# A change to a kernel

A Trainium2 kernel in Tile. Each change is traced through the code before it is run; then its result is given, and at the end why.

## The inputs

From the reference program:

~~~python
D_MODEL = 1024
BATCH = 1
SEQ = 1024
DEPTH = 2
CTX_LEN = 256
GRID_W = 64
N_MIXERS = 4
MLP_HIDDEN = 4 * D_MODEL
N_MOD = 6
NORM_EPS = 1e-6
NEG_INF = -1e30
ATTN_HEADS = 16
ATTN_KV_HEADS = 4
ATTN_GROUP = ATTN_HEADS // ATTN_KV_HEADS
HEAD_DIM = D_MODEL // ATTN_HEADS
WINDOW = 128
ATTN_BLOCK = 128
ROPE_BASE = 10000.0
ROPE_AXIS_DIM = HEAD_DIM // 2
ROPE_FREQS = ROPE_AXIS_DIM // 2
GLA_HEADS = 4
GLA_KEY_DIM = D_MODEL // 2
GLA_VAL_DIM = D_MODEL
GLA_DK = GLA_KEY_DIM // GLA_HEADS
GLA_DV = GLA_VAL_DIM // GLA_HEADS
GLA_GATE_RANK = 16
GLA_TAU = 16.0
SCAN_CHUNK = 64
RWKV_HEAD_SIZE = 64
RWKV_HEADS = D_MODEL // RWKV_HEAD_SIZE
RWKV_DECAY_RANK = 64
RWKV_AAA_RANK = 64
RWKV_GATE_RANK = 128
RWKV_LN_EPS = 64e-5
L2_EPS = 1e-12
HGRN_EXPAND = 128
HGRN_HEADS = D_MODEL // HGRN_EXPAND
HGRN_FORGET_DIM = HGRN_HEADS * HGRN_EXPAND
HGRN_IN_DIM = D_MODEL // HGRN_HEADS
N_ATTN_LAYERS = (DEPTH + 3) // N_MIXERS
N_GLA_LAYERS = (DEPTH + 2) // N_MIXERS
~~~

The reference program's inputs, by name, type and shape:

~~~text
x: float32 [1, 1024, 1024]
c: float32 [1, 1024]
ctx: float32 [1, 256, 1024]
c_ctx: float32 [1024]
w_mod: float32 [2, 1024, 6144]
b_mod: float32 [2, 6144]
g_pre_mix: float32 [2, 1024]
g_post_mix: float32 [2, 1024]
g_pre_mlp: float32 [2, 1024]
g_post_mlp: float32 [2, 1024]
w_mlp_in: float32 [2, 1024, 4096]
w_mlp_out: float32 [2, 4096, 1024]
attn_w_qkv: float32 [1, 1024, 1536]
attn_w_o: float32 [1, 1024, 1024]
attn_sink: float32 [1, 16]
gla_w_in: float32 [1, 1024, 3072]
gla_w_gate_down: float32 [1, 2, 1024, 16]
gla_w_gate_up: float32 [1, 2, 16, 512]
gla_gate_bias: float32 [1, 2, 512]
gla_g_norm: float32 [1, 256]
gla_w_o: float32 [1, 1024, 1024]
rwkv_mix: float32 [0, 6, 1024]
rwkv_w_rkv: float32 [0, 3, 1024, 1024]
rwkv_w0: float32 [0, 2, 1024]
rwkv_w_down: float32 [0, 2, 1024, 64]
rwkv_w_up: float32 [0, 2, 64, 1024]
rwkv_a0: float32 [0, 2, 1024]
rwkv_a_down: float32 [0, 2, 1024, 64]
rwkv_a_up: float32 [0, 2, 64, 1024]
rwkv_g_down: float32 [0, 1024, 128]
rwkv_g_up: float32 [0, 128, 1024]
rwkv_k_k: float32 [0, 1024]
rwkv_k_a: float32 [0, 1024]
rwkv_r_k: float32 [0, 16, 64]
rwkv_ln_w: float32 [0, 1024]
rwkv_ln_b: float32 [0, 1024]
rwkv_w_o: float32 [0, 1024, 1024]
hgrn_w_in: float32 [0, 1024, 3072]
hgrn_w_f: float32 [0, 2, 1024, 1024]
hgrn_lb: float32 [2, 1024]
hgrn_g_norm: float32 [0, 128]
hgrn_w_o: float32 [0, 1024, 1024]
~~~

## The kernel

This version passes the check below. Parts that the changes do not touch are left out, as marked.

~~~python
import math
from contextlib import ExitStack
import numpy as np
import concourse.bass as bass
import concourse.tile as tile
from concourse import mybir
from concourse.masks import make_identity
F32 = mybir.dt.float32
F32R = mybir.dt.float32r
AF = mybir.ActivationFunctionType
ALU = mybir.AluOpType
PSUM = bass.MemoryType.PSUM
DRAM = bass.MemoryType.DRAM
P = 128
D = 1024
KT = D // P
SEQ = 1024
CTX = 256
NC_T = CTX // P
NL_T = SEQ // P
NT = NC_T + NL_T
HID = 4096
HEADS = 16
KVH = 4
HD = 64
GRID_W = 64
EPS = 1e-6
BIG = 1e30
GH = 4
DK = 128
DV = 256
RANK = 16
TAU = 16.0
SLOTS = 45
LAG_T = 3
LAG_O = 4
class Acts:
    def __init__(self, kb, groups):
        self.kb, self.groups = kb, groups
        self.at = {i: (g, n) for g, grp in enumerate(groups) for n, i in enumerate(grp)}
        self.slots = [None] * len(groups)
    def alloc(self, g):
        if self.slots[g] is None:
            w = P * len(self.groups[g])
            per = 1024 // w
            self.slots[g] = [
                [self.kb.u((P, per, w), F32R, f"a{part}") for _ in range(KT // per)] for part in "hl"
            ]
        return self.slots[g]
    def pieces(self, i):
        g, n = self.at[i]
        sl = self.alloc(g)
        per = KT // len(sl[0])
        ts = slice(P * n, P * (n + 1))
        return [(per * j, per * (j + 1), sl[0][j][:, :, ts], sl[1][j][:, :, ts]) for j in range(len(sl[0]))]
    def group(self, g, k):
        sl = self.slots[g]
        per = KT // len(sl[0])
        return tuple(sl[part][k // per][:, k % per, :] for part in range(2))
    def tile(self, i, k):
        g, n = self.at[i]
        return tuple(a[:, P * n : P * (n + 1)] for a in self.group(g, k))
class Weights:
    def __init__(self, one):
        self.one, self.got = one, []
    def load(self, n=1):
        for _ in range(min(n, KT - len(self.got))):
            self.got.append(self.one(len(self.got)))
    def __getitem__(self, k):
        self.load(k + 1 - len(self.got))
        return self.got[k]
class Backbone:
    def __init__(self, es, tc, t, out):
        self.tc, self.nc, self.t, self.out = tc, tc.nc, t, out
        self.n = 0
        self.cp = es.enter_context(tc.tile_pool(name="cp", bufs=1))
        self.sm = es.enter_context(tc.tile_pool(name="sm", bufs=4))
        self.up = es.enter_context(tc.tile_pool(name="up", bufs=SLOTS))
        self.hp = es.enter_context(tc.tile_pool(name="hp", bufs=6))
        self.pp = es.enter_context(tc.tile_pool(name="pp", bufs=1, space=PSUM))
        self.dp = es.enter_context(tc.tile_pool(name="dp", bufs=1, space=DRAM))
    def nm(self, s):
        self.n += 1
        return f"{s}_{self.n}"
    def u(self, shape=(P, 1024), dt=F32, s="u"):
        free = int(np.prod(shape[1:]))
        tl = self.up.tile([P, 1024], dt, tag="u", name=self.nm(s))
        if len(shape) == 3:
            return tl[:, :free].rearrange("p (a b) -> p a b", a=shape[1])
        return tl[:, :free]
    def half(self, s="h", dt=F32):
        return self.hp.tile([P, 512], dt, tag="half", name=self.nm(s))
    def small(self, w, s="sm"):
        return self.sm.tile([P, w], F32, tag=f"s{w}", name=self.nm(s), bufs=12 if w == 2 else 6)
    def const(self, shape, s, dt=F32, tag=None):
        return self.cp.tile(list(shape), dt, tag=tag or s, name=s)
    def ps2(self, s="s"):
        return self.pp.tile([P, 1024], F32, tag="s", name=self.nm(s), bufs=2)
    def ps1(self, s="b"):
        return self.pp.tile([P, 512], F32, tag="b", name=self.nm(s), bufs=4)
    def split(self, src, hi, lo):
        self.nc.scalar.copy(hi, src)
        self.nc.vector.tensor_tensor(lo, src, hi.bitcast(F32), op=ALU.subtract)
    def weight(self, srcs, s="w"):
        raw = self.u(s=s + "r")
        for sl, ap in srcs:
            dst = raw[sl] if not callable(sl) else sl(raw)
            self.nc.sync.dma_start(dst, ap)
        hi, lo = self.u(dt=F32R, s=s + "h"), self.u(dt=F32R, s=s + "l")
        self.split(raw, hi, lo)
        return hi, lo
    def mm3(self, out, a, b, start, stop):
        mm = self.nc.tensor.matmul
        mm(out, a[0], b[0], start=start, stop=False)
        mm(out, a[0], b[1], start=False, stop=False)
        mm(out, a[1], b[0], start=False, stop=stop)
    def rms(self, x, junk):
        ss = self.small(1, "ss")
        self.nc.scalar.activation(junk, x, AF.Square, accum_out=ss)
        return self.rstd(ss, 1, 1.0 / D)
    def rstd(self, ss, w, inv_n):
        nc = self.nc
        r = self.small(w, "rs")
        nc.gpsimd.tensor_scalar(r, ss, inv_n, EPS, ALU.mult, ALU.add)
        nc.gpsimd.tensor_tensor(r, r, self.mhalf[:, :w], op=ALU.pow)
        return r
    def consts(self):
        nc, t = self.nc, self.t
        nc.scalar.preload_act_table_set("natural_log_exp_and_others")
        self.ident = self.const([P, P], "ident")
        make_identity(nc, self.ident)
        self.mhalf = self.const([P, 4], "mhalf")
        nc.gpsimd.memset(self.mhalf, -0.5)
        crow = self.half("crow")[:16, :P]
        nc.sync.dma_start(crow[0:8, :], t["c"].rearrange("o (k p) -> (o k) p", p=P))
        nc.sync.dma_start(crow[8:16, :], t["c_ctx"].rearrange("(k p) -> k p", p=P))
        self.xs = [self.x_in(0), self.x_in(1)]
        rows = self.half("rows")[:40, :P]
        nc.sync.dma_start(rows[0:16, :], t["g_pre_mix"].rearrange("l (k p) -> (l k) p", p=P))
        brows = self.half("brows")[:96, :P]
        nc.sync.dma_start(brows, t["b_mod"].rearrange("l (k p) -> (l k) p", p=P))
        nc.sync.dma_start(rows[16:32, :], t["g_pre_mlp"].rearrange("l (k p) -> (l k) p", p=P))
        nc.sync.dma_start(rows[32:40, :], t["gla_gate_bias"].rearrange("o d (k p) -> (o d k) p", p=P))
        sg = self.half("sg")[:16, :P]
        nc.scalar.activation(sg, crow, AF.Exp, scale=-1.0)
        nc.vector.tensor_scalar(sg, sg, 1.0, None, ALU.add)
        nc.vector.reciprocal(sg, sg)
        nc.vector.tensor_mul(crow, crow, sg)
        pc = self.ps1()
        nc.tensor.transpose(pc[:, 0:16], crow, self.ident[:16, :16])
        nc.tensor.transpose(pc[:, 16:56], rows, self.ident[:40, :40])
        nc.tensor.transpose(pc[:, 56:152], brows, self.ident[:96, :96])
        self.cT = self.const([P, 2 * KT + 30], "cT")
        nc.gpsimd.memset(self.cT, 0.0)
        nc.vector.tensor_copy(
            self.cT[:, : 2 * KT].rearrange("p (k s) -> p k s", s=2), pc[:, 0:16].rearrange("p (s k) -> p k s", s=2)
        )
        self.cols = self.const([P, 40], "cols")
        nc.vector.tensor_copy(self.cols, pc[:, 16:56])
        self.bcol = self.const([P, 2, 48], "bcol")
        nc.vector.tensor_copy(self.bcol, pc[:, 56:152].rearrange("p (l c) -> p l c", l=2))
    def mod_start(self, l, g):
        nc, t = self.nc, self.t
        st = {"l": l, "g": g, "k": 0, "ps": self.ps1("mod")}
        if g:
            j0, key = ((0, "g_post_mix"), (2, "g_post_mlp"))[g - 1]
            for n, src in (("brow", t["b_mod"][l : l + 1, 2048 * g + 512 * j0 :]), ("gp", t[key][l : l + 1])):
                rows = self.half(n)
                nc.gpsimd.memset(rows, 0.0)
                for j in range(2):
                    r = 32 * (j0 + j)
                    one = src[:, 512 * j : 512 * (j + 1)]
                    nc.sync.dma_start(rows[r : r + 2, :], one.rearrange("o n -> (o n)").partition_broadcast(2))
                st[n] = rows
        return st
    def mod_step(self, st):
        nc = self.nc
        k, g, l = st["k"], st["g"], st["l"]
        wm = []
        for h in range(2):
            raw = self.u(s="wm")
            c0 = 2048 * g + 1024 * h
            nc.sync.dma_start(raw, self.t["w_mod"][l, P * k : P * (k + 1), c0 : c0 + 1024])
            wm.append(raw)
        for j in range(4):
            nc.tensor.matmul(
                st["ps"][32 * j : 32 * (j + 1), :],
                self.cT[:, 2 * k : 2 * k + 32],
                wm[j // 2][:, 512 * (j % 2) : 512 * (j % 2 + 1)],
                start=(k == 0),
                stop=(k == KT - 1),
                tile_position=(0, 32 * j),
            )
        st["k"] += 1
        if st["k"] == KT:
            self.mod_end(st)
    def mod_end(self, st):
        nc, t = self.nc, self.t
        l, g = st["l"], st["g"]
        m = self.half("mod")
        nc.scalar.copy(m, st["ps"])
        pc = self.ps1("modT")
        for c in range(4):
            nc.tensor.transpose(pc[:, P * c : P * (c + 1)], m[:, P * c : P * (c + 1)], self.ident)
        mt = self.const([P, 4, 4, 2], f"mt{l}{g}")
        bias = self.bcol[:, l, 16 * g : 16 * (g + 1)].rearrange("p (j c) -> p j c", j=4)
        nc.vector.tensor_tensor(
            mt, pc.rearrange("p (c j s) -> p j c s", c=4, j=4)[:, :, :, 0:2],
            bias.unsqueeze(3).to_broadcast([P, 4, 4, 2]), op=ALU.add,
        )
        self.mt[l, g] = mt
        if g:
            gm = self.const([P, 512], f"gm{g}")
            nc.gpsimd.tensor_tensor(gm, m, st["brow"], op=ALU.add)
            nc.gpsimd.tensor_tensor(gm, gm, st["gp"], op=ALU.mult)
            self.gm[l, g] = gm
        if g == 0:
            self.pre[l, 0] = self.modcols(l, 0, mt[:, 0:2], mt[:, 2:4])
        if g == 2:
            self.pre[l, 1] = self.modcols(l, 1, self.mt[l, 1][:, 2:4], mt[:, 0:2])
    def mod_first(self):
        nc = self.nc
        G, S = (self.const([P, 2, KT], f"{n}00") for n in "GS")
        self.pre[0, 0] = G, S
        b1 = self.const([P, KT], "b1")
        nc.vector.tensor_scalar(b1, self.bcol[:, 0, 8:16], 1.0, None, ALU.add)
        w = self.t["w_mod"][0].rearrange("(k p) n -> p k n", p=P)
        def load(c):
            wm = [self.u((P, KT, P), s="wm") for _ in range(2)]
            for j in range(2):
                nc.sync.dma_start(wm[j], w[:, :, D * j + P * c : D * j + P * (c + 1)])
            return wm
        def step(c, wm):
            ps = self.ps1("mod")
            for k in range(KT):
                for j in range(2):
                    nc.tensor.matmul(
                        ps[32 * j : 32 * (j + 1), :P], self.cT[:, 2 * k : 2 * k + 32], wm[j][:, k, :],
                        start=(k == 0), stop=(k == KT - 1), tile_position=(0, 32 * j),
                    )
            m = self.half("mod")[:64, :P]
            nc.scalar.copy(m, ps[:64, :P])
            return m
        def turn(c, m):
            pc = self.ps1("modT")[:, :64]
            nc.tensor.transpose(pc, m, self.ident[:64, :64])
            nc.vector.tensor_scalar(G[:, :, c], pc[:, 32:34], b1[:, c : c + 1], self.cols[:, c : c + 1], ALU.add, ALU.mult)
            nc.vector.tensor_scalar(S[:, :, c], pc[:, 0:2], self.bcol[:, 0, c : c + 1], None, ALU.add)
        return load, step, turn
    def modcols(self, l, which, shift, scale):
        nc = self.nc
        G = self.const([P, 2, KT], f"G{l}{which}")
        S = self.const([P, 2, KT], f"S{l}{which}")
        c0 = 16 * which + 8 * l
        gcol = self.cols[:, c0 : c0 + 8]
        for s in range(2):
            sc = scale.rearrange("p j c s -> p s (j c)")[:, s, :]
            nc.vector.scalar_tensor_tensor(G[:, s, :], sc, 1.0, gcol, ALU.add, ALU.mult)
            nc.vector.tensor_copy(S[:, s, :], shift.rearrange("p j c s -> p s (j c)")[:, s, :])
        return G, S
    def gate_rows(self, l, which, s):
        nc = self.nc
        gm = self.gm[l, 1 + which]
        row = self.u(s="grow")
        for j in range(2):
            r = 32 * (2 * which + j) + s
            pb = self.ps1("grow")
            nc.tensor.matmul(pb, self.ident[:, r : r + 1].to_broadcast([P, P]), gm, start=True, stop=True)
            nc.scalar.copy(row[:, 512 * j : 512 * (j + 1)], pb)
        return row
    def normed(self, x, junk=None):
        nc = self.nc
        xn = self.u(s="xn") if junk is None else x
        if junk is not None:
            x3 = x.rearrange("p (a b) -> p a b", a=junk.shape[1])
        r = self.rms(x, xn) if junk is None else self.rms(x3, junk)
        nc.vector.tensor_scalar(xn, x, r, None, ALU.mult)
        return xn
    def modulated(self, xn, l, which, s, dst):
        nc = self.nc
        G, S = self.pre[l, which]
        for q in range(2):
            pt = self.ps1("xt")
            for k in range(4):
                kk = 4 * q + k
                nc.tensor.transpose(pt[:, P * k : P * (k + 1)], xn[:, P * kk : P * (kk + 1)], self.ident)
            h = self.half("h").rearrange("p (k t) -> p k t", k=4)
            for k in range(4):
                kk = 4 * q + k
                src = pt[:, P * k : P * (k + 1)]
                sc, sh = G[:, s, kk : kk + 1], S[:, s, kk : kk + 1]
                if k % 2 == 0:
                    nc.scalar.activation(h[:, k, :], src, AF.Identity, scale=sc, bias=sh)
                else:
                    nc.vector.tensor_scalar(h[:, k, :], src, sc, sh, ALU.mult, ALU.add)
            for k0, k1, hi, lo in dst:
                a, b = max(k0, 4 * q), min(k1, 4 * q + 4)
                if a < b:
                    self.split(h[:, a - 4 * q : b - 4 * q, :], hi[:, a - k0 : b - k0, :], lo[:, a - k0 : b - k0, :])
    def post_norm(self, y, x, grow):
        nc = self.nc
        r = self.rms(y, self.junk)
        o = self.u(s="xo")
        nc.vector.tensor_tensor(o, y, grow, op=ALU.mult)
        nc.vector.scalar_tensor_tensor(o, o, r, x, ALU.mult, ALU.add)
        return o
    def x_in(self, i):
        t = self.t
        x = self.u(s="x")
        src = t["ctx"][0, P * i : P * (i + 1), :] if i < NC_T else t["x"][0, P * (i - NC_T) : P * (i - NC_T + 1), :]
        self.nc.sync.dma_start(x, src)
        return x
# ... lines 313 to 333 left out
    def qkv_weights(self, k):
        w = self.t["attn_w_qkv"][0]
        self.wq.append(self.weight([(slice(None), w[P * k : P * (k + 1), 0:1024])], "wq"))
        if k % 2 == 0:
            src = w[P * k : P * (k + 2), 1024:1536].rearrange("(a p) n -> p a n", p=P)
            hi, lo = self.weight([(lambda r: r.rearrange("p (a n) -> p a n", a=2), src)], "wkv")
            for a in range(2):
                self.wkv.append((hi[:, 512 * a : 512 * (a + 1)], lo[:, 512 * a : 512 * (a + 1)]))
    def qkv_mm(self, h, i, k, pq, pkv):
        a, wq = h.tile(i, k), self.wq[k]
        for n in range(2):
            sl = slice(512 * n, 512 * (n + 1))
            self.mm3(pq[:, sl], a, (wq[0][:, sl], wq[1][:, sl]), k == 0, k == KT - 1)
        self.mm3(pkv, a, self.wkv[k], k == 0, k == KT - 1)
    def first_tiles(self, xs, h, pre):
        nc = self.nc
        load, step, turn = self.mod_first()
        self.wq, self.wkv = [], []
        wm = [load(0)]
# ... lines 353 to 363 left out
        G, S = self.pre[0, 0]
        def operand(k):
            t = self.half("h")[:, : 2 * P]
            nc.vector.tensor_scalar(t, xT[k // 4][:, k % 4, :], G[:, 1, k : k + 1], S[:, 1, k : k + 1], ALU.mult, ALU.add)
            self.split(t, *h.group(0, k))
# ... lines 369 to 389 left out
    def qkv_tile(self, i, h):
        pq, pkv = self.ps2("q"), self.ps1("kv")
        for k in range(KT):
            self.qkv_mm(h, i, k, pq, pkv)
        self.qkv_out(i, pq, pkv)
    def qkv_out(self, i, pq, pkv):
        nc = self.nc
        q = self.u(s="q")
        nc.scalar.activation(q, pq, AF.Copy, scale=-(HD**-0.5))
        if i % 2 == 0:
            self.kv[i // 2] = self.u((P, 2, 512), s="kv")
        kv = self.kv[i // 2][:, i % 2, :]
        nc.scalar.copy(kv, pkv)
        self.q[i] = q
    def rotary(self, i):
        if i >= NC_T:
            self.rotate(self.kv[i // 2][:, i % 2, 0:256], 4, i - NC_T)
            self.rotate(self.q[i], 16, i - NC_T)
    def keys(self, i):
        nc = self.nc
        st = {}
        def double():
            st["two"] = self.half("k2")
            src = self.kv[i // 2][:, i % 2, 0:256].rearrange("p (g d) -> p g d", g=KVH)
            two = st["two"].rearrange("p (g c d) -> p g c d", g=KVH, c=2)
            for c in range(2):
                nc.gpsimd.tensor_scalar(two[:, :, c, :], src, 1.0, 0.0, ALU.mult, ALU.add)
        def turn():
            pt = self.ps1("kt")
            for g in range(KVH):
                nc.tensor.transpose(pt[:, P * g : P * (g + 1)], st["two"][:, P * g : P * (g + 1)], self.ident)
            st["kt"] = self.half("kt")
            nc.scalar.copy(st["kt"], pt)
# ... lines 423 to 441 left out
        st = {}
        halves = (slice(0, 64), slice(64, 128))
        def turn():
            pt = self.ps1("qt")
            for c in range(4):
                j = 4 * g + c
                nc.tensor.transpose(pt[:, P * c : P * (c + 1)], self.q[i][:, P * j : P * (j + 1)], self.ident)
            st["pt"] = pt.rearrange("p (c t) -> p c t", c=4)
            qs[i, g] = self.u((P, 8, P), F32R, s="qs")
            st["q2"] = qs[i, g].rearrange("p (c b) t -> p c b t", b=2)
            for b in range(2):
                nc.scalar.copy(st["q2"][halves[b], :, b, :], st["pt"][halves[b]])
        def low(b):
            q2 = st["q2"]
            nc.vector.tensor_tensor(
                q2[halves[1 - b], :, b, :], st["pt"][halves[b]], q2[halves[b], :, b, :].bitcast(F32), op=ALU.subtract
            )
        return [turn, lambda: low(0), lambda: low(1)]
    def rotate(self, x, nh, b):
        nc = self.nc
        w = 32 * nh
        def half(ap, i):
            v = ap.rearrange("p (g two f) -> p g two f", two=2, f=16)[:, :, i, :]
            return v.rearrange("p (h a) f -> p h a f", a=2)
        def tab(c):
            v = self.rope[:, c, b, :].rearrange("p (a f) -> p a f", a=2)
            return v.unsqueeze(1).to_broadcast([P, nh, 2, 16])
        def tmp(tt):
            return tt.rearrange("p (h a f) -> p h a f", a=2, f=16)
# ... lines 471 to 479 left out
    def block(self, i):
        if i < NC_T:
            return 0, 0, CTX, self.mask[:, 384:640], list(range(NC_T))
        b = i - NC_T
        k0, k1 = max(b - 1, 0), min(b + 2, NL_T)
        nloc = P * (k1 - k0)
        if b == NL_T - 1:
            mask = self.mask.rearrange("p (a k) -> p a k", a=2)[:, :, 0:256]
        else:
            mask = self.mask[:, 384 - nloc : 640]
        return k0, k1, nloc + CTX, mask, [NC_T + k for k in range(k0, k1)] + list(range(NC_T))
    def scores(self, i, p, i4, qs):
        nc = self.nc
        k0, k1, w, mask, _ = self.block(i)
        off = 768 - w
        ps = [self.ps2("sc") for _ in range(2)]
# ... lines 496 to 505 left out
        def like(ap):
            return ap if len(mask.shape) == 2 else ap.rearrange("p (a k) -> p a k", a=2)
        c0 = 8 * p + 2 * i4
        nm, sums, den = self.small(2, "nm"), self.small(2, "sum"), self.small(2, "den")
        probs = []
        st = {"probs": probs, "nm": nm, "sums": sums, "den": den, "c0": c0}
# ... lines 512 to 524 left out
    def divided(self, st):
        nc = self.nc
        den, probs = st["den"], st["probs"]
        nc.vector.reciprocal(den, den)
        for e in range(2):
            nc.gpsimd.tensor_scalar(probs[e], probs[e], den[:, e : e + 1], 0.0, ALU.mult, ALU.add)
# ... lines 531 to 538 left out
        res = {}
# ... lines 540 to 552 left out
    def values(self, i, p, i4, pT):
# ... lines 554 to 568 left out
        if i4 == 3:
            if p == 0:
                self.oT[i] = self.u((P, 8, P), s="oT")
            nc.scalar.copy(self.oT[i][:, 4 * p : 4 * (p + 1), :], po.rearrange("p (a b) -> p a b", a=4))
    def attention(self, steps, weights, o_ready):
        self.kl = [[self.u(dt=F32R, s="kl") for _ in range(KVH)] for _ in range(2)]
        pairs = [(i, p, i4) for i in range(NT) for p in range(2) for i4 in range(4)]
# ... lines 576 to 579 left out
        for t in range(len(pairs) + LAG_O):
# ... lines 581 to 583 left out
            if 1 <= t <= len(pairs):
                self.divided(probs[t - 1])
            if t >= LAG_T and t - LAG_T < len(pairs):
                pT[t - LAG_T] = self.turned(pairs[t - LAG_T][0], probs.pop(t - LAG_T)["probs"])
            if t >= LAG_O:
                self.values(*pairs[t - LAG_O], pT.pop(t - LAG_O))
            if t < len(pairs) and i4 == 0:
                nxt = (i, 1) if p == 0 else (i + 1, 0)
                q = self.queries(qs, *nxt) if nxt[0] < NT else []
                key = i + 2 if i >= NC_T else NC_T + 1
                k = self.keys(key) if (p == 1 if i >= NC_T else i == 1 and p == 1) and key < NT else []
                side = [k[0:1], q[0:1] + k[1:2], q[1:2] + k[2:3], q[2:3] + k[3:4]]
            for f in side.pop(0) if side else ():
                f()
            if t in steps:
                steps[t]()
            if t >= len(pairs) - 20 and t % 4 == 0 or t >= len(pairs):
                weights.load()
            if t == len(pairs) - 1:
                o_ready()
    def o_weights_attn(self):
        w = self.t["attn_w_o"][0].rearrange("(p b i d) n -> p i b d n", p=2, b=2, i=4)
        return Weights(
            lambda k: self.weight([(slice(64 * e, 64 * (e + 1)), w[k // 4, k % 4, e]) for e in range(2)], "wo")
        )
    def out_proj(self, o, wo, between):
        py = self.ps2("y")
        for k in range(KT):
            for n in range(2):
                sl = slice(512 * n, 512 * (n + 1))
                self.mm3(py[:, sl], (o[0][:, k, :], o[1][:, k, :]), (wo[k][0][:, sl], wo[k][1][:, sl]), k == 0, k == KT - 1)
            if k == KT // 2 - 1:
                between()
        return py
    def mlp_in(self, l, n):
        src = self.t["w_mlp_in"][l][:, P * n : P * (n + 1)].rearrange("(k p) n -> p k n", p=P)
        return self.weight([(lambda r: r.rearrange("p (k n) -> p k n", k=KT), src)], "wi")
    def mlp(self, l, h, hooks, finish, nxt, rest, tail=2, halved=None):
        nc = self.nc
# ... lines 623 to 626 left out
        def load_out(n):
            return self.weight([(slice(None), w_out[P * n : P * (n + 1), :])], "wu")
        def hidden(wi, a, gi):
            nw = P * len(groups[gi])
            ph = self.ps1("ph")
            for k in range(KT):
                wk = (wi[0][:, P * k : P * (k + 1)], wi[1][:, P * k : P * (k + 1)])
                self.mm3(ph[:, :nw], wk, h.group(gi, k), k == 0, k == KT - 1)
            r = self.half("relu")[:, :nw]
            nc.scalar.activation(r, ph[:, :nw], AF.Relu)
            nc.gpsimd.tensor_tensor(r, r, r, op=ALU.mult)
            self.split(r, *(part[:, a % 2, :nw] for part in hid[gi][a // 2]))
        acc, ahead = {}, []
        for b, units in enumerate(blocks):
            hid = [
                [
                    (self.u((P, 2, 512), F32R, "hdh"), self.u((P, 2, 512), F32R, "hdl"))
                    for _ in range(0, len(units), 2)
                ]
                for _ in groups
            ]
            wo = []
            if b == 0:
                wi = nxt
                for gi in range(len(groups)):
                    for a in range(2):
                        if gi == len(groups) - 1:
                            ahead.append(self.mlp_in(l, 2 + a))
                        if gi == 0:
                            wo.append(load_out(a))
                        hidden(wi[a], a, gi)
                        if rest and (a == 0 or len(groups) == 2):
                            rest.pop(0)()
            else:
                for a, unit in enumerate(units):
                    wi = ahead.pop(0)
                    n = unit + 1 + len(ahead)
                    if len(ahead) < 4 - len(groups) and n < HID // P:
                        ahead.append(self.mlp_in(l, n))
                    for gi in range(len(groups)):
                        hidden(wi, a, gi)
                    wo.append(load_out(unit))
            for hook in hooks.pop(0) if hooks else ():
                hook()
            end = b == len(blocks) - 1
            for gi, grp in enumerate(groups):
                for ti, i in enumerate(grp):
                    last = end and i == halved
                    pys = [self.ps1("py") for _ in range(2)] if last else None
                    py = None if last else self.ps2("py")
                    ts = slice(P * ti, P * (ti + 1))
                    for n in range(2):
                        sl = slice(512 * n, 512 * (n + 1))
                        for a in range(len(units)):
                            lhsT = [part[:, a % 2, ts] for part in hid[gi][a // 2]]
                            rhs = [part[:, sl] for part in wo[a]]
                            self.mm3(pys[n] if last else py[:, sl], lhsT, rhs, a == 0, a == len(units) - 1)
                        if last:
                            nc.vector.tensor_add(acc[i][:, sl], acc[i][:, sl], pys[n])
                            finish(i, acc[i], n)
                    if b == 0:
                        acc[i] = self.u(s="acc")
                        nc.scalar.copy(acc[i], py)
                    elif not last:
                        nc.vector.tensor_add(acc[i], acc[i], py)
                        if end:
                            finish(i, acc[i])
        if halved is None:
            for i in range(NT, NT + 4):
                finish(i, None)
    def gla_consts(self):
        nc, t = self.nc, self.t
        tail = self.const([P, 768], "tail", F32R, tag="mask")
        self.reset, self.zc = tail[:, :512].bitcast(F32), tail[:, 512:]
        nc.gpsimd.memset(self.reset, 1.0)
        nc.gpsimd.memset(self.reset.rearrange("p (c t) -> p c t", t=P)[:, :, 0:1], 0.0)
        ones = self.half("ones")[:, :P]
        nc.gpsimd.memset(ones, 1.0)
        tri = self.half("tri")[:, :P]
        nc.gpsimd.affine_select(
            out=tri, in_=ones, pattern=[[1, P]], compare_op=ALU.is_gt, fill=0.0, base=0, channel_multiplier=-1
        )
        self.after = self.const([P, P], "after", mybir.dt.int32)
        nc.vector.tensor_copy(self.after, tri)
        self.twice = self.const([P, P], "twice")
        nc.vector.tensor_add(self.twice, ones, self.ident)
        nc.sync.dma_start(self.gnorm, t["gla_g_norm"].partition_broadcast(P).rearrange("q o v -> q (o v)"))
        self.mid = [self.const([P, 2, NT], f"mid{h}") for h in range(GH)]
        self.tot = [self.const([P, 2, NT], f"tot{h}") for h in range(GH)]
        self.fac = [self.const([P, 2, NT], f"fac{h}") for h in range(GH)]
        self.ogd = [self.dp.tile([P, D], F32, name=f"ogd{i}") for i in range(NL_T)]
        self.gk, self.gq, self.gkc, self.gv = {}, {}, {}, {}
    def gla_col_weights(self, c0):
        w = self.t["gla_w_in"][0]
        res = []
        for q in range(4):
            src = w[256 * q : 256 * (q + 1), c0 : c0 + 512].rearrange("(a p) n -> p a n", p=P)
            hi, lo = self.weight([(lambda r: r.rearrange("p (a n) -> p a n", a=2), src)], "wg")
            for a in range(2):
                res.append((hi[:, 512 * a : 512 * (a + 1)], lo[:, 512 * a : 512 * (a + 1)]))
        return res
    def gla_head_weights(self, c0):
        src = self.t["gla_w_in"][0][:, c0 : c0 + P].rearrange("(k p) n -> p k n", p=P)
        hi, lo = self.weight([(lambda r: r.rearrange("p (k n) -> p k n", k=KT), src)], "wh")
        return [(hi[:, P * k : P * (k + 1)], lo[:, P * k : P * (k + 1)]) for k in range(KT)]
    def rows_proj(self, h, i, w):
        pv = self.ps1("rp")
        for k in range(KT):
            self.mm3(pv, h.tile(i, k), w[k], k == 0, k == KT - 1)
        return pv
    def gla_v(self, h, i, w, hp):
        if i % 2 == 0:
            self.gv[hp, i // 2] = self.u((P, 2, 512), s="gv")
        self.nc.scalar.copy(self.gv[hp, i // 2][:, i % 2, :], self.rows_proj(h, i, w))
    def gla_og(self, h, i, w, n):
        nc = self.nc
        og, px = self.half("og"), self.rows_proj(h, i, w)
        nc.scalar.activation(og, px, AF.Exp, scale=-1.0)
        nc.scalar.activation(og, og, AF.Ln, bias=1.0)
        nc.scalar.activation(og, og, AF.Exp, scale=-1.0)
        nc.vector.tensor_tensor(og, og, px, op=ALU.mult)
        og3 = og.rearrange("p (a v) -> p a v", a=2)
        nc.gpsimd.tensor_tensor(og3, og3, self.gnorm.unsqueeze(1).to_broadcast([P, 2, DV]), op=ALU.mult)
        nc.sync.dma_start(self.ogd[i - NC_T][:, 512 * n : 512 * (n + 1)], og)
    def gla_down(self, h):
        nc, t = self.nc, self.t
        raw = self.u((P, KT, P), s="gd")
        nc.gpsimd.memset(raw, 0.0)
        for d in range(2):
            src = t["gla_w_gate_down"][0, d].rearrange("(k p) r -> p k r", p=P)
            for o in (0, 32, 64, 96):
                nc.sync.dma_start(raw[:, :, o + RANK * d : o + RANK * (d + 1)], src)
        gdn = [self.u((P, KT, P), F32R, s="gd" + x) for x in "hl"]
        self.split(raw, *gdn)
        raw = self.u((P, 2, 512), s="gu")
        nc.gpsimd.memset(raw, 0.0)
        for d in range(2):
            for o in (0, 32, 64, 96):
                r = o + RANK * d
                nc.sync.dma_start(raw[r : r + RANK, d, :], t["gla_w_gate_up"][0, d])
        self.gup = self.u((P, 2, 512), F32R, s="gup")
        nc.scalar.copy(self.gup, raw)
        for o in (32, 96):
            sl = slice(o, o + 32)
            nc.vector.tensor_tensor(self.gup[sl], raw[sl], self.gup[sl].bitcast(F32), op=ALU.subtract)
        self.zd = []
        zl = self.u((P, 2, 512), F32R, s="zl")
        for g, grp in enumerate(h.groups):
            w = P * len(grp)
            pz = self.ps1("zd")[:, :w]
            for k in range(KT):
                self.mm3(pz, [part[:, k, :] for part in gdn], h.group(g, k), k == 0, k == KT - 1)
# ... lines 779 to 785 left out
    def chunks(g):
        return slice(0, 2) if g == 0 else slice(4 * g - 2, 4 * g + 2)
# ... lines 788 to 810 left out
        res = []
# ... lines 812 to 879 left out
    def kchunk(self, head, d, i):
        if i < NC_T:
            return self.gkc[head // 2][:, 2 * (head % 2) + d, P * i : P * (i + 1)]
        return self.lat_chunk(self.gk[head], d, i)
    @staticmethod
    def lat_chunk(pair, d, i):
        g, n = divmod(i - NC_T, 4)
        return pair[g][:, d, P * n : P * (n + 1)]
    def gla_turn(self, hp, d, i):
        nc = self.nc
        pt = self.ps1("kT")
        for e in range(2):
            nc.tensor.transpose(pt[:, P * e : P * (e + 1)], self.kchunk(2 * hp + e, d, i), self.ident)
        kt = self.half("kt")[:, : 2 * P]
        nc.scalar.copy(kt, pt[:, : 2 * P])
        return kt
# ... lines 896 to 911 left out
    def gla_scaled(self, hp, d, prev, q, r):
        for e in range(2):
            sl = slice(DV * e, DV * (e + 1))
            fac = self.fac[2 * hp + e][:, d, prev : prev + 1]
            self.nc.gpsimd.tensor_scalar(r[:, sl], q[:, sl], fac, 0.0, ALU.mult, ALU.add)
# ... lines 917 to 949 left out
    def gla_forward(self, hp, back):
# ... lines 951 to 953 left out
        for i in range(NT):
# ... lines 955 to 962 left out
            if i >= NC_T:
                po = self.ps2("oo")[:, :512]
                v = self.gv[hp, i // 2][:, i % 2, :]
                for e in range(2):
                    head = 2 * hp + e
                    sl = slice(DV * e, DV * (e + 1))
                    nc.tensor.matmul(po[:, sl], self.lat_chunk(self.gq[head], 1, i), back[i][:, sl], start=True, stop=False)
                    nc.tensor.matmul(po[:, sl], am[:, e, :], v[:, sl], start=False, stop=False)
                    nc.tensor.matmul(po[:, sl], self.lat_chunk(self.gq[head], 0, i), r[:, sl], start=False, stop=True)
                yield i, po
            kt, am = nxt, nam
    def gla_out(self, i, o0, o1):
        nc = self.nc
        sg = self.u(s="sg")
        nc.sync.dma_start(sg, self.ogd[i - NC_T])
        on = self.u(s="on")
        ss = self.small(4, "ss4")
        for hd in range(GH):
            src = (o0, o1)[hd // 2][:, DV * (hd % 2) : DV * (hd % 2 + 1)]
            sl = slice(DV * hd, DV * (hd + 1))
            nc.scalar.activation(on[:, sl], src, AF.Square, accum_out=ss[:, hd : hd + 1])
        r = self.rstd(ss, 4, 1.0 / DV)
        for hd in range(GH):
            src = (o0, o1)[hd // 2][:, DV * (hd % 2) : DV * (hd % 2 + 1)]
            sl = slice(DV * hd, DV * (hd + 1))
            nc.vector.scalar_tensor_tensor(on[:, sl], src, r[:, hd : hd + 1], sg[:, sl], ALU.mult, ALU.mult)
        return on
    def turn(self, on):
        hi, lo = self.u((P, KT, P), F32R, "oh"), self.u((P, KT, P), F32R, "ol")
        for g in range(2):
            pt = self.ps1("oT")
            for k in range(4):
                kk = 4 * g + k
                self.nc.tensor.transpose(pt[:, P * k : P * (k + 1)], on[:, P * kk : P * (kk + 1)], self.ident)
            sl = slice(4 * g, 4 * (g + 1))
            self.split(pt.rearrange("p (a b) -> p a b", a=4), hi[:, sl, :], lo[:, sl, :])
        return hi, lo
    def stream(self, i):
        return 1 if i < NC_T else 0
    def run(self):
        nc, t = self.nc, self.t
        self.mt, self.gm, self.pre = {}, {}, {}
        self.q, self.oT = {}, {}
        groups = [[0, 1], [2, 3, 4, 5], [6, 7, 8, 9]]
        lat_groups = groups[1:]
        self.kv, self.po = {}, {}
        h = Acts(self, [[0, 1]])
        def pre(i):
            h = Acts(self, [[i]])
            dst = h.pieces(i)
            xn = self.normed(xs.pop(0), dst[0][2])
            self.modulated(xn, 0, 0, self.stream(i), dst)
            if i + 2 < NT:
                xs.append(self.x_in(i + 2))
            return h
        with self.tc.manual_schedule():
            self.consts()
            xs = self.xs
            pq, pkv, h = self.first_tiles(xs, h, pre)
        self.attn_consts()
        for i in range(2):
            self.qkv_out(i, pq[i], pkv[i])
        st = [self.mod_start(0, 1)]
        for i in range(2, NT):
            nxt = pre(i + 1) if i + 1 < NT else None
            if i == NT - 2:
                self.kc = [self.u((P, KVH, CTX), F32R, s="kc") for _ in range(2)]
                self.qs = {}
                for f in self.keys(0) + self.keys(1) + self.queries(self.qs, 0, 0):
                    f()
            self.qkv_tile(i, h)
            h = nxt
            if i < NT - 2:
                self.rotary(i)
            for _ in range(2 if i > 2 else 0):
                if st[-1]["k"] == KT and len(st) < 2:
                    st.append(self.mod_start(0, 2))
                if st[-1]["k"] < KT:
                    self.mod_step(st[-1])
        wo = self.o_weights_attn()
        def mod_more():
            if st[-1]["k"] == KT:
                st.append(self.mod_start(0, 2))
            self.mod_step(st[-1])
        more = 2 * KT - sum(s["k"] for s in st)
        steps = {30: lambda: self.rotary(NT - 2), 50: lambda: self.rotary(NT - 1)}
        steps |= {5 + 8 * n: mod_more for n in range(more)}
        ready = {}
        def o_ready():
            ready["rows"] = [self.gate_rows(0, 0, s) for s in range(2)]
            ready["o"] = parts(0)
            ready["x"] = self.x_in(0)
        def parts(i):
            hi, lo = self.u((P, KT, P), F32R, "oh"), self.u((P, KT, P), F32R, "ol")
            self.split(self.oT[i], hi, lo)
            return hi, lo
        self.attention(steps, wo, o_ready)
        rows = ready["rows"]
        later = self.const([P, 768], "later", tag="rope")
        self.gnorm, self.junk = later[:, :DV], later[:, DV:].bitcast(mybir.dt.bfloat16)
        x1d = [self.dp.tile([P, D], F32, name=f"x1d{i}") for i in range(NT)]
        h1 = Acts(self, groups)
        def mixing(tiles, parts, wo, x_of, row_of, keep, h, l, o, x, last):
            tiles = list(tiles)
            n = len(tiles)
            o, x, y, xn = {0: o}, {0: x}, {}, {}
            def residual(s):
                i = tiles[s]
                x1 = self.post_norm(y.pop(s), x.pop(s), row_of(i))
                nc.gpsimd.dma_start(keep(i), x1)
                xn[s] = x1
            def onward(s):
                i = tiles[s]
                self.modulated(xn.pop(s), l, 1, self.stream(i), h.pieces(i))
            def normed(s):
                xn[s] = self.normed(xn[s])
            for s in range(n):
                if s + 1 < n:
                    o[s + 1] = parts(tiles[s + 1])
                    x[s + 1] = x_of(tiles[s + 1])
                def between():
                    if s >= 1:
                        residual(s - 1)
                    if s >= 2:
                        onward(s - 2)
                    if s >= 1:
                        normed(s - 1)
                y[s] = self.out_proj(o.pop(s), wo, between)
                if s == n - 1:
                    last()
            residual(n - 1)
            return [lambda: (onward(n - 2), normed(n - 1)), lambda: onward(n - 1)]
        first = {}
        def mlp_ready():
            first["wi"] = [self.mlp_in(0, n) for n in range(2)]
        rest = mixing(
            range(NT), parts, wo, self.x_in, lambda i: rows[self.stream(i)], lambda i: x1d[i], h1, 0,
            ready["o"], ready["x"], mlp_ready,
        )
        mods = []
        def mod_next():
            if not mods or mods[-1]["k"] == KT:
                mods.append(self.mod_start(1, len(mods)))
            self.mod_step(mods[-1])
        def gla_first():
            first["rows"] = [self.gate_rows(0, 1, s) for s in range(2)]
            first["wv"] = self.gla_col_weights(1024)
        hooks = [[mod_next] * (2 if b < 9 else 1) for b in range(15)] + [[gla_first]]
        x2d = [self.dp.tile([P, D], F32, name=f"x2d{i}") for i in range(NL_T)]
        h2 = Acts(self, groups)
        x1, xn = {}, {}
        def load_x1(i):
            x1[i] = self.u(s="x1")
            nc.sync.dma_start(x1[i], x1d[i])
        rs = {}
        def finish0(i, y):
            if i < NT:
                if i == 0:
                    load_x1(0)
                if i + 1 < NT:
                    load_x1(i + 1)
                rs[i] = self.rms(y, self.junk)
            if 1 <= i <= NT:
                x2 = xn[i - 1]
                nc.vector.scalar_tensor_tensor(x2, x2, rs.pop(i - 1), x1.pop(i - 1), ALU.mult, ALU.add)
                if i - 1 >= NC_T:
                    nc.sync.dma_start(x2d[i - 1 - NC_T], x2)
            if 3 <= i <= NT + 2:
                self.modulated(xn.pop(i - 3), 1, 0, self.stream(i - 3), h2.pieces(i - 3))
            if i < NT:
                nc.gpsimd.tensor_tensor(y, y, first["rows"][self.stream(i)], op=ALU.mult)
                xn[i] = y
            if 1 <= i <= NT:
                to = self.u(s="xn")
                rs[i - 1] = self.rms(x2, to)
                xn[i - 1] = x2, to
            if 2 <= i <= NT + 1:
                x2, to = xn[i - 2]
                nc.vector.tensor_scalar(to, x2, rs.pop(i - 2), None, ALU.mult)
                xn[i - 2] = to
            if i >= 4:
                self.gla_v(h2, i - 4, first["wv"], 0)
        self.gla_consts()
        self.mlp(0, h1, hooks, finish0, first["wi"], rest)
        lat = range(NC_T, NT)
        ready = {}
        def weights(head):
            return self.gla_head_weights(P * 4 + P * head), self.gla_head_weights(P * head)
        def heads_ready(n, hp):
            if n == 4:
                ready["w"] = weights(2 * hp)
            if n == 6:
                ready["ex"] = self.gla_running(2 * hp, 0, self.gla_gates(2 * hp, 0))
        def heads(hp):
            ex, w = ready["ex"], ready["w"]
            for head in range(2 * hp, 2 * hp + 2):
                nxt = []
                def between():
                    if head % 2 == 0:
                        nxt.extend(weights(head + 1))
                ex = self.gla_head(h2, head, *w, ex, head % 2, between)
                w = nxt
# ... lines 1165 to 1185 left out
        w = t["gla_w_o"][0]
        wo = Weights(lambda k: self.weight([(slice(None), w[P * k : P * (k + 1), :])], "wo"))
        back = self.gla_backward(1)
        on = {}
        for i, po in self.gla_forward(1, back):
            on[i] = self.gla_out(i, o0[i], po)
            wo.load()
        def mixed(i):
            return self.turn(on[i])
        row = self.gate_rows(1, 0, 0)
        x3d = [self.dp.tile([P, D], F32, name=f"x3d{i}") for i in range(NL_T)]
        h3 = Acts(self, lat_groups)
        def x2_in(i):
            x = self.u(s="x2")
            nc.sync.dma_start(x, x2d[i - NC_T])
            return x
        def mlp1_ready():
            first["wi"] = [self.mlp_in(1, n) for n in range(2)]
# ... lines 1204 to 1208 left out
        def last_rows():
            last["row"] = self.gate_rows(1, 1, 0)
            for i in lat:
                x = last["x"][i] = self.u(s="x3")
                nc.sync.dma_start(x, x3d[i - NC_T])
# ... lines 1214 to 1241 left out
        def output(i):
            o, r = ends.pop(i)
            nc.vector.scalar_tensor_tensor(o, o, r, last["x"][i], ALU.mult, ALU.add)
            nc.sync.dma_start(self.out[0, P * (i - NC_T) : P * (i - NC_T + 1), :], o)
        self.mlp(1, h3, [[] for _ in range(14)] + [[last_rows]], finish1, first["wi"], rest, 4, NT - 1)
def backbone(tc, t, out):
    with ExitStack() as es:
        Backbone(es, tc, t, out).run()
def rope_tables():
    f = np.arange(16, dtype=np.float32)
    inv = np.float32(10000.0) ** (-f * np.float32(2.0) / np.float32(32.0))
    pos = np.arange(SEQ)
    row, col = (pos // GRID_W).astype(np.float32), (pos % GRID_W).astype(np.float32)
    ang = np.concatenate([row[:, None] * inv, col[:, None] * inv], axis=1).astype(np.float32)
    tab = np.stack([np.cos(ang), np.sin(ang)]).astype(np.float32)
    return np.ascontiguousarray(tab.reshape(2, NL_T, P, 32).transpose(2, 0, 1, 3))
_INS = [
# ... lines 1259 to 1262 left out
def kernel(**inputs):
# ... lines 1264 to 1268 left out
    t = {
        n[3:]: nc.dram_tensor(n, a.shape, mybir.dt.from_np(a.dtype), kind="ExternalInput").ap()
        for n, a in arrays.items()
    }
    out = nc.dram_tensor("out_0", (1, SEQ, D), F32, kind="ExternalOutput").ap()
# ... lines 1274 to 1278 left out
~~~

## The check

Each version is built for the chip and then run in the instruction-level simulator with its race detector on. The run must end, and the outputs must be finite and agree with the reference within bounds. A version can fail by a data race, a semaphore race, a deadlock, NaN or inf, wrong values, a read of memory that it has not written, or a refusal by the build. The simulator fills memory that was never written with NaN and refuses most reads of bytes that still belong to an earlier tile. Tile gives a tile its slot at its first write; tiles of one tag take their slots in the order in which the code first writes them, while other ready work may be reordered; a deadlock over slots is found when the kernel is built.

## Change 1, to the kernel above

~~~diff
--- before.py
+++ after.py
@@ -32,6 +32,7 @@
 RANK = 16
 TAU = 16.0
 SLOTS = 45
+MODM = [0] + [4] * 6 + [3] * 8
 LAG_T = 3
 LAG_O = 4
 class Acts:
@@ -155,24 +156,27 @@
         nc.vector.tensor_copy(
             self.cT[:, : 2 * KT].rearrange("p (k s) -> p k s", s=2), pc[:, 0:16].rearrange("p (s k) -> p k s", s=2)
         )
+        self.ones = self.const([P, 32], "ones")
+        nc.gpsimd.memset(self.ones, 1.0)
         self.cols = self.const([P, 40], "cols")
         nc.vector.tensor_copy(self.cols, pc[:, 16:56])
         self.bcol = self.const([P, 2, 48], "bcol")
         nc.vector.tensor_copy(self.bcol, pc[:, 56:152].rearrange("p (l c) -> p l c", l=2))
     def mod_start(self, l, g):
+        return {"l": l, "g": g, "k": 0, "ps": self.ps1("mod")}
+    def mod_rows(self, l, g):
         nc, t = self.nc, self.t
-        st = {"l": l, "g": g, "k": 0, "ps": self.ps1("mod")}
-        if g:
-            j0, key = ((0, "g_post_mix"), (2, "g_post_mlp"))[g - 1]
-            for n, src in (("brow", t["b_mod"][l : l + 1, 2048 * g + 512 * j0 :]), ("gp", t[key][l : l + 1])):
-                rows = self.half(n)
-                nc.gpsimd.memset(rows, 0.0)
-                for j in range(2):
-                    r = 32 * (j0 + j)
-                    one = src[:, 512 * j : 512 * (j + 1)]
-                    nc.sync.dma_start(rows[r : r + 2, :], one.rearrange("o n -> (o n)").partition_broadcast(2))
-                st[n] = rows
-        return st
+        j0, key = ((0, "g_post_mix"), (2, "g_post_mlp"))[g - 1]
+        res = []
+        for n, src in (("brow", t["b_mod"][l : l + 1, 2048 * g + 512 * j0 :]), ("gp", t[key][l : l + 1])):
+            rows = self.half(n)
+            nc.gpsimd.memset(rows, 0.0)
+            for j in range(2):
+                r = 32 * (j0 + j)
+                one = src[:, 512 * j : 512 * (j + 1)]
+                nc.sync.dma_start(rows[r : r + 2, :], one.rearrange("o n -> (o n)").partition_broadcast(2))
+            res.append(rows)
+        return res
     def mod_step(self, st):
         nc = self.nc
         k, g, l = st["k"], st["g"], st["l"]
@@ -192,6 +196,8 @@
                 tile_position=(0, 32 * j),
             )
         st["k"] += 1
+        if g and st["k"] == KT - 1:
+            st["rows"] = self.mod_rows(l, g)
         if st["k"] == KT:
             self.mod_end(st)
     def mod_end(self, st):
@@ -211,13 +217,69 @@
         self.mt[l, g] = mt
         if g:
             gm = self.const([P, 512], f"gm{g}")
-            nc.gpsimd.tensor_tensor(gm, m, st["brow"], op=ALU.add)
-            nc.gpsimd.tensor_tensor(gm, gm, st["gp"], op=ALU.mult)
+            nc.gpsimd.tensor_tensor(gm, m, st["rows"][0], op=ALU.add)
+            nc.gpsimd.tensor_tensor(gm, gm, st["rows"][1], op=ALU.mult)
             self.gm[l, g] = gm
         if g == 0:
             self.pre[l, 0] = self.modcols(l, 0, mt[:, 0:2], mt[:, 2:4])
         if g == 2:
             self.pre[l, 1] = self.modcols(l, 1, self.mt[l, 1][:, 2:4], mt[:, 0:2])
+    def mod_sums(self, l):
+        nc, t = self.nc, self.t
+        def load(n):
+            j, k = divmod(n, KT)
+            raw = self.u(s="wm")
+            nc.sync.dma_start(raw, t["w_mod"][l, P * k : P * (k + 1), D * j : D * (j + 1)])
+            return raw
+        raw = load(0)
+        for n in range(6 * KT):
+            j, k = divmod(n, KT)
+            streams = range(2 if j < 2 else 1)
+            if k == 0:
+                acc = [self.u(s="ma") for _ in streams]
+            for s in streams:
+                c = self.cT[:, 2 * k + s : 2 * k + s + 1]
+                if k == 0:
+                    nc.vector.tensor_scalar(acc[s], raw, c, None, ALU.mult)
+                else:
+                    nc.vector.scalar_tensor_tensor(acc[s], raw, c, acc[s], ALU.mult, ALU.add)
+            if k == KT - 1:
+                self.mod_columns(l, j, acc) if j % 3 < 2 else self.mod_gate(l, j // 3, acc[0])
+            if n + 1 < 6 * KT:
+                raw = load(n + 1)
+            yield
+    def mod_columns(self, l, j, acc):
+        nc = self.nc
+        which = j // 3
+        pc = self.ps1("modT")[:, : KT * len(acc)].rearrange("p (s c) -> p s c", c=KT)
+        for s, a in enumerate(acc):
+            for c in range(KT):
+                nc.tensor.matmul(pc[:, s, c : c + 1], a[:, P * c : P * (c + 1)], self.ones[:, 0:1], start=True, stop=True)
+        if j % 3 == 0:
+            self.pre[l, which] = [self.const([P, 2, KT], f"{n}{l}{which}") for n in "GS"]
+        out = self.pre[l, which][1 - j % 3]
+        c0 = 16 * which + 8 * l
+        for s in range(len(acc)):
+            nc.vector.tensor_tensor(out[:, s, :], pc[:, s, :], self.bcol[:, l, KT * j : KT * (j + 1)], op=ALU.add)
+            if j % 3 == 1:
+                nc.vector.scalar_tensor_tensor(
+                    out[:, s, :], out[:, s, :], 1.0, self.cols[:, c0 : c0 + KT], ALU.add, ALU.mult
+                )
+    def mod_gate(self, l, which, acc):
+        nc = self.nc
+        ps = self.ps1("mod")
+        rows = slice(64 * which, 64 * (which + 1))
+        for h in range(2):
+            r = 64 * which + 32 * h
+            nc.tensor.matmul(
+                ps[r : r + 32, :], self.ones, acc[:, 512 * h : 512 * (h + 1)], start=True, stop=True, tile_position=(0, r)
+            )
+        bias, gain = self.mod_rows(l, 1 + which)
+        gm = self.const([P, 512], f"gm{1 + which}")
+        nc.gpsimd.memset(gm, 0.0)
+        nc.vector.tensor_tensor(gm[rows], ps[rows], bias[rows], op=ALU.add)
+        nc.vector.tensor_tensor(gm[rows], gm[rows], gain[rows], op=ALU.mult)
+        self.gm[l, 1 + which] = gm
     def mod_first(self):
         nc = self.nc
         G, S = (self.const([P, 2, KT], f"{n}00") for n in "GS")
@@ -666,9 +728,11 @@
                     for gi in range(len(groups)):
                         hidden(wi, a, gi)
                     wo.append(load_out(unit))
-            for hook in hooks.pop(0) if hooks else ():
-                hook()
             end = b == len(blocks) - 1
+            todo = hooks.pop(0) if hooks else []
+            if end:
+                for hook in todo:
+                    hook()
             for gi, grp in enumerate(groups):
                 for ti, i in enumerate(grp):
                     last = end and i == halved
@@ -684,6 +748,8 @@
                         if last:
                             nc.vector.tensor_add(acc[i][:, sl], acc[i][:, sl], pys[n])
                             finish(i, acc[i], n)
+                    if not end and i % 2 and todo:
+                        todo.pop(0)()
                     if b == 0:
                         acc[i] = self.u(s="acc")
                         nc.scalar.copy(acc[i], py)
@@ -1045,7 +1111,7 @@
                 st.append(self.mod_start(0, 2))
             self.mod_step(st[-1])
         more = 2 * KT - sum(s["k"] for s in st)
-        steps = {30: lambda: self.rotary(NT - 2), 50: lambda: self.rotary(NT - 1)}
+        steps = {16: lambda: self.rotary(NT - 2), 24: lambda: self.rotary(NT - 1)}
         steps |= {5 + 8 * n: mod_more for n in range(more)}
         ready = {}
         def o_ready():
@@ -1099,15 +1165,11 @@
             range(NT), parts, wo, self.x_in, lambda i: rows[self.stream(i)], lambda i: x1d[i], h1, 0,
             ready["o"], ready["x"], mlp_ready,
         )
-        mods = []
-        def mod_next():
-            if not mods or mods[-1]["k"] == KT:
-                mods.append(self.mod_start(1, len(mods)))
-            self.mod_step(mods[-1])
+        mods = self.mod_sums(1)
         def gla_first():
             first["rows"] = [self.gate_rows(0, 1, s) for s in range(2)]
             first["wv"] = self.gla_col_weights(1024)
-        hooks = [[mod_next] * (2 if b < 9 else 1) for b in range(15)] + [[gla_first]]
+        hooks = [[lambda: next(mods, None)] * n for n in MODM] + [[gla_first]]
         x2d = [self.dp.tile([P, D], F32, name=f"x2d{i}") for i in range(NL_T)]
         h2 = Acts(self, groups)
         x1, xn = {}, {}
~~~

### Trace

1. The hunks, in diff order:
- `MODM`: one 0, six 4s, eight 3s. Sum 48, length 15.
- `consts`: new `self.ones`, [128,32] F32 in `cp`, 128 bytes per partition, memset by GpSimd.
- `mod_start`/`mod_rows`: the two `half` row tiles move to a separate function.
- `mod_step`/`mod_end`: rows are made when `st["k"] == KT - 1` and read as `st["rows"]`.
- `mod_sums`, `mod_columns`, `mod_gate`: layer 1 modulation by Vector multiply-add in tag `u`, then matmuls with ones into tag `b`; writes `pre[1,*]`, `gm[1,*]`.
- `mlp`: hooks run between tiles, except in the end block.
- `steps`: rotary at 16 and 24 instead of 30 and 50.
- `run`: `mods` is a generator, and `hooks` is built from `MODM`.

2. Layer 0 rows. For g=1 or 2, the seventh `mod_step` makes k=7 and `mod_rows` runs; the eighth calls `mod_end`, which reads `st["rows"][0]` and `[1]`. g=0 has no rows and no gm. The offset `2048 * g + 512 * j0` is 2048 for g=1 and 4096+1024=5120 for g=2, as before. The two halves are held for one step instead of eight, so `hp` pressure falls.

3. Hook count. The printed loop consumes two units in block 0, and `hooks` has 16 lists; 32 units with `tail=2` suggest 16 blocks, though the line that builds `blocks` is left out. Odd tiles 1,3,5,7,9 give five places per block, and no list of hooks before the last exceeds 4, so none is dropped. Trips: block 1 runs n=0..3, block 2 n=4..7, block 6 ends at n=23, block 14 runs n=45..47. The 48th `next` finishes n=47 and loads nothing more. `gla_first` sits in list 15 and runs under `if end`. In the second MLP, `last_rows` is list 14, which `tail=4` makes the end block (14*2+4=32).

4. Values of `mod_columns`. `w_mod` columns `D*j` go shift, scale, gate for each half. j=0 writes `pre[1,0][1]`=S and j=1 writes `[0]`=G; j=3 and j=4 do the same for which=1. The matmul of `a[:, P*c:P*(c+1)]` (K=128, M=128) with ones [128,1] puts column sums on partitions. Bias `bcol[:, 1, 8j:8j+8]` matches. G becomes (scale+1)*`cols[c0:c0+8]`, as in `modcols`. Stream 1 of which=1 is never written; is it read? The second MLP takes `h3` over `lat_groups`, and `stream` gives 0 there, so the printed callers do not read it.

5. Several `start=True` matmuls share one bank in `pc`. Each is a complete one-matmul group, and the Trainium skill's PSUM page says `first_mm` clears bits over the bank, not data. Earlier columns therefore survive. One column is one fp32 word, and Vector reads one PSUM input beside SBUF.

6. `mod_gate`. For which=0 the outputs lie at partitions 0 and 32; for which=1 at 64 and 96, with `tile_position=(0, r)` equal to the start partition. `ones` is [128,32], so each output has 32 rows. `gm[rows]`, `ps[rows]`, `bias[rows]`, `gain[rows]` all start at 0 or all at 64, so no Vector op has SBUF inputs in different quadrants. `gate_rows` picks r=32*(2*which+j)+0, a row where bias and gain were loaded. It contracts over all 128 partitions of `gm`, and `nc.gpsimd.memset(gm, 0.0)` covers the other 64. No NaN enters.

7. Does the second `gm2` tile deadlock? Tag `gm2` has one slot in `cp`. `mod_gate(1,1)` writes it in block 14 while `gate_rows(0, 1, s)` reads the layer 0 tile in block 15. The memset must wait for that read, so meanwhile `ps` (one of four `b`), `bias` and `gain` (two of six `half`) stay held. Block 15's `hidden` needs one `ph` and one `relu` at a time, and `gate_rows` one `pb`; three banks and four halves remain. None of these needs the new gm. Slots come from a free pool rather than strict rotation, and other ready work may pass. The wait ends. For `gm1`, `gate_rows(0,0)` is already behind.

8. Tag `u` is the tight place: 45 slots. During the first MLP from block 2: `h1` holds 4+8+8=20, `acc` 10, `hid` 6, total 36. At unit a=1 after `hidden`: `wo[0]` 2, `ahead` 2, total 40. Modulation holds two sums for j<2 plus one prefetched `raw`: 43. `load_out` needs raw, hi, lo: 46. Is this a deadlock?

9. The prefetched `raw` has its consumer in the next `next(mods)`, later in the code. That consumer is a Vector multiply-add into existing `acc` tiles for k>0; it needs only `cT`, `raw` and `acc`, so it is ready and may be scheduled early. It frees `raw`. The next `load` cannot take that slot ahead of `wo[1]`'s lo, because first writes of one tag keep code order. So 42+3=45 fits exactly. After that, wo is 4 and the total is 44 with sums, leaving one for the next raw.

10. The boundary cases. At block 3 the next step is n=8 with k=0: its raw cannot be consumed without new sums, but the old sums are freed by `mod_columns` matmuls, which need only a `b` bank. Held: 40+1+3=44. During n=8: 42+1+2=45, then raw 9 reuses raw 8. From n=16 there is one sum, one slot less.

11. Earlier at a=1, `mlp_in` comes before `hidden`: 30+3+`wi` 2+`hid` 6+`wo[0]` 2=43, plus 3. `hidden(1)` writes tiles already allocated and frees `wi`, and the prefetched raw can go as well; it closes. In block 1, `ahead` starts with two, no append occurs at a=0, and modulation starts only in the output phase: 42+raw+2=45, after which raw 1 reuses raw 0. Block 0 has `MODM[0]=0`, so its peak with `rest` is unchanged.

12. Rotary. Step 16 is tile 2 and step 24 tile 3. `mod_more` keys are 5+8n, odd, so the `|=` overwrites neither. Keys for tile 8 are called at i=6, p=1, t=52; queries for 8 come at i=7. Both follow. The temporaries of `rotate` are left out; they are transient and only their time moves. The `rope` slot is reused only after attention.

13. `self.ones` is memset in `consts`, long before block 1. `cT` columns 2k+s are the same stream order as before. `scalar_tensor_tensor` with an SBUF [P,1] scalar and in-place output is elementwise; all tiles start at partition 0.

14. Forecast: the riskiest new access is the pair of sums in tag `u`, which brings the count to exactly 45. It closes on `nc.vector.scalar_tensor_tensor(acc[s], raw, c, acc[s], ...)` being ready and releasing `raw`. The held `gm2` wait also closes. No fault is found, with residual risk in slot scheduling and in unseen `rotate` lines, so a pass is expected.

Verdict before the run: it passes the check (chance of passing: 80 in 100).

### Result

The version passed the check.

## Why change 1 passed

A near version read memory that it had not written, or went out of bounds:

~~~text
RuntimeError: Attempt to read data for sbuf tensor gm1_9791 (id: 1242) accessed memory that's potentially conflicting with
  - gm1_1417 (line 97, 
~~~

From that version to this one:

~~~diff
--- before.py
+++ after.py
@@ -277,4 +277,5 @@
         bias, gain = self.mod_rows(l, 1 + which)
         gm = self.const([P, 512], f"gm{1 + which}")
+        nc.gpsimd.memset(gm, 0.0)
         nc.vector.tensor_tensor(gm[rows], ps[rows], bias[rows], op=ALU.add)
         nc.vector.tensor_tensor(gm[rows], gm[rows], gain[rows], op=ALU.mult)
~~~

The rule comes from the setting of the check and from the message: the simulator refuses most reads of bytes that still belong to an earlier tile. Apart from the memset, `mod_gate` writes only `gm[rows]`, 64 of the 128 partitions. `gate_rows` passes the whole of `gm` to a matmul whose `self.ident[:, r : r + 1].to_broadcast([P, P])` selects one row but contracts over all 128.

`self.const([P, 512], f"gm{1 + which}")` comes from `cp` with `bufs=1`, so layer 1's `gm1` takes the slot of layer 0's. Without `nc.gpsimd.memset(gm, 0.0)`, partitions 64 to 127 still belong to the old tile. The near version differs only by that line, and its message names `gm1_9791` read against `gm1_1417`: two tiles of one tag. The message as printed does not name the reader; likely it is the matmul of `gate_rows(1, 0, 0)`.

The memset covers all 128 partitions, and the two Vector operations then overwrite their 64. In the passing kernel before the change, `nc.gpsimd.tensor_tensor(gm, m, st["brow"], op=ALU.add)` wrote every row. On a chip the old finite values would meet zero weights; not run.

The trace in hindsight. The forecast was right. Step 6 decided it: the contraction runs over 128 partitions and the memset covers the 64 that the gate does not write. It gave NaN as the danger; for `gm1` the near version's message shows the old tile's ownership instead. Step 14 ranks tag `u` as the riskiest place, while the near version broke in `gm`. The counts of 43, 46 and 45 recount. The pass settles the waits of steps 7 to 11 for the build and simulator, though not the exact schedule. Step 3 rested on the left-out `blocks` line, step 12 on left-out `rotate` lines, and step 9 on a guess at early scheduling.

To carry over. When a change writes only some partitions of a tile that a matmul still contracts over in full, check that something writes the remaining partitions first, especially where the tile reuses an earlier tile's slot.
